# Splitting the RMS-norm square root into its own scheduled piece, with new spacing in the agenda and in the closing norms

A Trainium2 kernel in raw Bass, reviewed for correctness before it was run.

## The reference

~~~python
import jax, jax.numpy as jnp
from jax import lax
import numpy as np
D_MODEL = 1024
BATCH = 1
SEQ = 512
DEPTH = 2
DEC_BATCH = 8
DEC_SEQ = 1
PAST_LEN = 1024
PAGE_SIZE = 128
N_EVEN = (DEPTH + 1) // 2
N_ODD = DEPTH // 2
D_CONV = D_MODEL // 2
CONV_W = 3
N_HEADS_B = 8
HEAD_DIM_B = (D_MODEL // 2) // N_HEADS_B
D_ATT = N_HEADS_B * HEAD_DIM_B
DILATED_PAIRS = ((128, 1), (512, 4), (2048, 16))
WINDOW_MAX = max(w for w, _ in DILATED_PAIRS)
ATT_BLOCK = 128
NEG_INF = -1e30
POOL_WINDOWS = (2, 4, 8, 16)
POOL_GROUP = D_MODEL // len(POOL_WINDOWS)
POOL_STATE = max(POOL_WINDOWS) - 1
PEER_HEADS = 8
PEER_QDIM = 256
PEER_HALF = PEER_QDIM // 2
N_KEYS = 128
N_EXPERTS = N_KEYS * N_KEYS
PEER_TOPK = 16
PEER_CHUNK = 256
NORM_EPS = 1e-6
kernel_name = 'hybrid_conv_dilated_pool_peer_step'
def rms_norm(x, g):
    x32 = x.astype(jnp.float32)
    r = lax.rsqrt(jnp.mean(x32 * x32, axis=-1, keepdims=True) + NORM_EPS)
    return (x32 * r).astype(x.dtype) * g
def split_projection(h, w_in):
    p = h @ w_in
    cuts = [D_CONV, 2 * D_CONV, 3 * D_CONV, 3 * D_CONV + D_ATT, 3 * D_CONV + 2 * D_ATT]
    return jnp.split(p, cuts, axis=-1)
def gated_short_conv(gate_b, u_hist, conv_w):
    T = gate_b.shape[1]
    y = conv_w[0] * u_hist[:, 0:T]
    for i in range(1, CONV_W):
        y = y + conv_w[i] * u_hist[:, i:i + T]
    return gate_b * y
def to_heads(t):
    return t.reshape(t.shape[0], t.shape[1], N_HEADS_B, HEAD_DIM_B)
def dilated_branch_prompt(q, k, v, window, dil):
    b, S, H, hd = q.shape
    n_back = window // dil
    L = S // dil
    nb = -(-L // ATT_BLOCK)
    pad_end = nb * ATT_BLOCK - L
    def residues(t):
        return t.reshape(b, L, dil, H, hd).transpose(0, 2, 1, 3, 4).reshape(b * dil, L, H, hd)
    qb = jnp.pad(residues(q), ((0, 0), (0, pad_end), (0, 0), (0, 0))).reshape(b * dil, nb, ATT_BLOCK, H, hd)
    def band(t):
        tb = jnp.pad(residues(t), ((0, 0), (ATT_BLOCK, pad_end), (0, 0), (0, 0)))
        tb = tb.reshape(b * dil, nb + 1, ATT_BLOCK, H, hd)
        return jnp.concatenate([tb[:, :-1], tb[:, 1:]], axis=2)
    kb, vb = band(k), band(v)
    s = jnp.einsum('bnqhd,bnkhd->bnhqk', qb, kb)
    qi = jnp.arange(ATT_BLOCK)[:, None]
    ki = jnp.arange(2 * ATT_BLOCK)[None, :]
    dist = qi + ATT_BLOCK - ki
    key_pos = (jnp.arange(nb) * ATT_BLOCK - ATT_BLOCK)[:, None, None] + ki[None]
    mask = ((dist >= 0) & (dist <= n_back))[None] & (key_pos >= 0)
    s = jnp.where(mask[None, :, None], s, NEG_INF)
    m = jnp.max(s, axis=-1, keepdims=True)
    p = jnp.exp(s - m)
    den = jnp.sum(p, axis=-1)
    o = jnp.einsum('bnhqk,bnkhd->bnqhd', p, vb) / den.transpose(0, 1, 3, 2)[..., None]
    lse = (m[..., 0] + jnp.log(den)).transpose(0, 1, 3, 2)
    o = o.reshape(b * dil, nb * ATT_BLOCK, H, hd)[:, :L]
    lse = lse.reshape(b * dil, nb * ATT_BLOCK, H)[:, :L]
    o = o.reshape(b, dil, L, H, hd).transpose(0, 2, 1, 3, 4).reshape(b, S, H, hd)
    lse = lse.reshape(b, dil, L, H).transpose(0, 2, 1, 3).reshape(b, S, H)
    return o, lse
def dilated_branch_sample(q, k_all, v_all, window, dil, wb):
    T = q.shape[1]
    n_back = window // dil
    idx = wb + jnp.arange(T)[:, None] - jnp.arange(n_back + 1)[None, :] * dil
    valid = idx >= 0
    idx = jnp.maximum(idx, 0)
    kg = k_all[:, idx]
    vg = v_all[:, idx]
    s = jnp.einsum('bthd,btjhd->bhtj', q, kg)
    s = jnp.where(valid[None, None], s, NEG_INF)
    m = jnp.max(s, axis=-1, keepdims=True)
    p = jnp.exp(s - m)
    den = jnp.sum(p, axis=-1)
    o = jnp.einsum('bhtj,btjhd->bthd', p, vg) / den.transpose(0, 2, 1)[..., None]
    lse = (m[..., 0] + jnp.log(den)).transpose(0, 2, 1)
    return o, lse
def combine_branches(branches):
    o = jnp.stack([br[0] for br in branches])
    lse = jnp.stack([br[1] for br in branches])
    wts = jax.nn.softmax(lse, axis=0)
    return jnp.sum(wts[..., None] * o, axis=0)
def even_mixer_prompt(h, w_in, conv_w, w_out):
    b, S, _ = h.shape
    gate_b, gate_c, xv, q, k, v = split_projection(h, w_in)
    u_hist = jnp.pad(gate_c * xv, ((0, 0), (CONV_W - 1, 0), (0, 0)))
    y_a = gated_short_conv(gate_b, u_hist, conv_w)
    q, k, v = to_heads(q), to_heads(k), to_heads(v)
    qf = q.astype(jnp.float32) * HEAD_DIM_B ** -0.5
    kf, vf = k.astype(jnp.float32), v.astype(jnp.float32)
    y_b = combine_branches([dilated_branch_prompt(qf, kf, vf, w, d) for w, d in DILATED_PAIRS])
    y_b = y_b.reshape(b, S, D_ATT).astype(h.dtype)
    out = jnp.concatenate([y_a, y_b], axis=-1) @ w_out
    wb = min(WINDOW_MAX, S)
    return out, u_hist[:, -(CONV_W - 1):], k[:, S - wb:], v[:, S - wb:]
def even_mixer_sample(h, conv_state, k_state, v_state, w_in, conv_w, w_out):
    b, T, _ = h.shape
    gate_b, gate_c, xv, q, k, v = split_projection(h, w_in)
    u_hist = jnp.concatenate([conv_state.astype(h.dtype), gate_c * xv], axis=1)
    y_a = gated_short_conv(gate_b, u_hist, conv_w)
    q, k, v = to_heads(q), to_heads(k), to_heads(v)
    wb = k_state.shape[1]
    k_all = jnp.concatenate([k_state.astype(h.dtype), k], axis=1)
    v_all = jnp.concatenate([v_state.astype(h.dtype), v], axis=1)
    qf = q.astype(jnp.float32) * HEAD_DIM_B ** -0.5
    kf, vf = k_all.astype(jnp.float32), v_all.astype(jnp.float32)
    y_b = combine_branches([dilated_branch_sample(qf, kf, vf, w, d, wb) for w, d in DILATED_PAIRS])
    y_b = y_b.reshape(b, T, D_ATT).astype(h.dtype)
    out = jnp.concatenate([y_a, y_b], axis=-1) @ w_out
    return out, u_hist[:, -(CONV_W - 1):], k_all[:, -wb:], v_all[:, -wb:]
def pool_mix(u, pool_w, pool_b, pool_scale, n_out):
    b, L, _ = u.shape
    u32 = u.astype(jnp.float32)
    csum = jnp.concatenate([jnp.zeros_like(u32[:, :1]), jnp.cumsum(u32, axis=1)], axis=1)
    rows = jnp.arange(1, L + 1, dtype=jnp.float32)
    groups = []
    for g, w in enumerate(POOL_WINDOWS):
        c = csum[:, :, g * POOL_GROUP:(g + 1) * POOL_GROUP]
        lagged = jnp.pad(c[:, :L + 1 - w], ((0, 0), (w - 1, 0), (0, 0)))
        mean = (c[:, 1:] - lagged) / jnp.minimum(rows, w)[None, :, None]
        groups.append(mean - u32[:, :, g * POOL_GROUP:(g + 1) * POOL_GROUP])
    y = jnp.stack(groups, axis=2)[:, L - n_out:].astype(u.dtype)
    y = jnp.einsum('btgc,gcd->btgd', y, pool_w) + pool_b
    return y.reshape(b, n_out, D_MODEL) * pool_scale
def peer_ffn(h, wq, subkeys, u_tab, v_tab):
    b, T, D = h.shape
    n = b * T
    chunk = min(PEER_CHUNK, n)
    n_chunks = -(-n // chunk)
    hc = jnp.pad(h.reshape(n, D), ((0, n_chunks * chunk - n), (0, 0))).reshape(n_chunks, chunk, D)
    sk = subkeys.astype(jnp.float32)
    def retrieve(hb):
        q = (hb @ wq).astype(jnp.float32).reshape(chunk, PEER_HEADS, 2, PEER_HALF)
        s = jnp.einsum('nhcd,hckd->nhck', q, sk)
        sv, si = lax.top_k(s, PEER_TOPK)
        cand = (sv[:, :, 0, :, None] + sv[:, :, 1, None, :]).reshape(chunk, PEER_HEADS, PEER_TOPK * PEER_TOPK)
        cs, ci = lax.top_k(cand, PEER_TOPK)
        i1 = jnp.take_along_axis(si[:, :, 0], ci // PEER_TOPK, axis=-1)
        i2 = jnp.take_along_axis(si[:, :, 1], ci % PEER_TOPK, axis=-1)
        expert = i1 * N_KEYS + i2
        g = jax.nn.softmax(cs, axis=-1)
        act = jax.nn.gelu(jnp.einsum('nd,nhkd->nhk', hb, u_tab[expert]).astype(jnp.float32), approximate=False)
        return jnp.einsum('nhk,nhkd->nd', (g * act).astype(hb.dtype), v_tab[expert])
    out = lax.map(retrieve, hc)
    return out.reshape(n_chunks * chunk, D)[:n].reshape(b, T, D)
def setup_inputs(seed: int = 0) -> dict:
    key = jax.random.key(seed)
    ks = jax.random.split(key, 20)
    f32 = jnp.float32
    wb = min(WINDOW_MAX, PAST_LEN)
    def nrm(k, shape, scale):
        return jax.random.normal(k, shape, f32) * scale
    return {
        'x_prompt': nrm(ks[0], (BATCH, SEQ, D_MODEL), 1.0),
        'x_sample': nrm(ks[1], (DEC_BATCH, DEC_SEQ, D_MODEL), 1.0),
        'state_conv': nrm(ks[2], (N_EVEN, DEC_BATCH, CONV_W - 1, D_CONV), 1.0),
        'state_win_k': nrm(ks[3], (N_EVEN, DEC_BATCH, wb, N_HEADS_B, HEAD_DIM_B), 1.0),
        'state_win_v': nrm(ks[4], (N_EVEN, DEC_BATCH, wb, N_HEADS_B, HEAD_DIM_B), 1.0),
        'state_pool': nrm(ks[5], (N_ODD, DEC_BATCH, POOL_STATE, D_MODEL), 1.0),
        'norm_mix': 1.0 + nrm(ks[6], (DEPTH, D_MODEL), 0.1),
        'w_in_ab': nrm(ks[7], (N_EVEN, D_MODEL, 3 * D_CONV + 3 * D_ATT), D_MODEL ** -0.5),
        'conv_w': nrm(ks[8], (N_EVEN, CONV_W, D_CONV), 0.5),
        'w_out_ab': nrm(ks[9], (N_EVEN, D_CONV + D_ATT, D_MODEL), (D_CONV + D_ATT) ** -0.5),
        'pool_w': nrm(ks[10], (N_ODD, len(POOL_WINDOWS), POOL_GROUP, POOL_GROUP), POOL_GROUP ** -0.5),
        'pool_b': nrm(ks[11], (N_ODD, len(POOL_WINDOWS), POOL_GROUP), 0.01),
        'pool_scale': 1.0 + nrm(ks[12], (N_ODD, D_MODEL), 0.1),
        'norm_ffn': 1.0 + nrm(ks[13], (DEPTH, D_MODEL), 0.1),
        'peer_wq': nrm(ks[14], (DEPTH, D_MODEL, PEER_HEADS * PEER_QDIM), D_MODEL ** -0.5),
        'peer_subkeys': nrm(ks[15], (DEPTH, PEER_HEADS, 2, N_KEYS, PEER_HALF), PEER_HALF ** -0.5),
        'peer_u': nrm(ks[16], (DEPTH, N_EXPERTS, D_MODEL), D_MODEL ** -0.5),
        'peer_v': nrm(ks[17], (DEPTH, N_EXPERTS, D_MODEL), 0.2),
        'norm_final': 1.0 + nrm(ks[18], (D_MODEL,), 0.1),
    }
def reference(x_prompt, x_sample, state_conv, state_win_k, state_win_v, state_pool,
              norm_mix, w_in_ab, conv_w, w_out_ab, pool_w, pool_b, pool_scale,
              norm_ffn, peer_wq, peer_subkeys, peer_u, peer_v, norm_final):
    xp, xs = x_prompt, x_sample
    conv_p, conv_s, wk_p, wk_s, wv_p, wv_s, pool_p, pool_s = [], [], [], [], [], [], [], []
    for l in range(DEPTH):
        hp = rms_norm(xp, norm_mix[l])
        hs = rms_norm(xs, norm_mix[l])
        if l % 2 == 0:
            e = l // 2
            op, cp, kp, vp = even_mixer_prompt(hp, w_in_ab[e], conv_w[e], w_out_ab[e])
            osm, cs, ksm, vsm = even_mixer_sample(hs, state_conv[e], state_win_k[e], state_win_v[e],
                                                  w_in_ab[e], conv_w[e], w_out_ab[e])
            conv_p.append(cp); conv_s.append(cs)
            wk_p.append(kp); wk_s.append(ksm)
            wv_p.append(vp); wv_s.append(vsm)
        else:
            o = l // 2
            op = pool_mix(hp, pool_w[o], pool_b[o], pool_scale[o], hp.shape[1])
            pool_p.append(hp[:, -POOL_STATE:])
            hcat = jnp.concatenate([state_pool[o].astype(hs.dtype), hs], axis=1)
            osm = pool_mix(hcat, pool_w[o], pool_b[o], pool_scale[o], hs.shape[1])
            pool_s.append(hcat[:, -POOL_STATE:])
        xp = xp + op
        xs = xs + osm
        xp = xp + peer_ffn(rms_norm(xp, norm_ffn[l]), peer_wq[l], peer_subkeys[l], peer_u[l], peer_v[l])
        xs = xs + peer_ffn(rms_norm(xs, norm_ffn[l]), peer_wq[l], peer_subkeys[l], peer_u[l], peer_v[l])
    y_prompt = rms_norm(xp, norm_final)
    y_sample = rms_norm(xs, norm_final)
    return (y_prompt, y_sample, jnp.stack(conv_p), jnp.stack(conv_s), jnp.stack(wk_p), jnp.stack(wk_s),
            jnp.stack(wv_p), jnp.stack(wv_s), jnp.stack(pool_p), jnp.stack(pool_s))
_drawn_inputs = setup_inputs
def setup_inputs(seed=0):
    import zlib
    import numpy as np
    out = dict(_drawn_inputs(seed))
    spreads = {}
    factors = {'pool_b': 6.141}
    for name, (base, spread) in spreads.items():
        noise = np.random.default_rng([zlib.crc32(name.encode()), seed]).standard_normal(out[name].shape)
        drawn = base * np.exp(spread * noise) if base else spread * noise
        out[name] = __import__('jax').numpy.asarray(drawn.astype(out[name].dtype))
    for name, factor in factors.items():
        out[name] = (out[name] * factor).astype(out[name].dtype)
    return out
~~~

## The kernel before

This version passed the check below.

Parts that the change does not touch are left out, as marked.

~~~python
import concourse.bass as bass
from concourse import mybir
from concourse.alu_op_type import AluOpType as ALU
from contextlib import ExitStack
import math
f32 = mybir.dt.float32
u32 = mybir.dt.uint32
i32 = mybir.dt.int32
ACT = mybir.ActivationFunctionType
AX = mybir.AxisListType
P = 128
D = 1024
KD = D // P
SEQ = 512
T = SEQ // P
B = 8
L = 2
NH = 8
HD = 64
DA = NH * HD
CA = DA // P
PAST = 1024
PH = 8
HC = 2 * PH
NK = 128
NE = NK * NK
TOP = 16
EPS = 1e-6
NEG = -1e30
LOWEST = -3.0e38
POOL_W = (2, 4, 8, 16)
NG = len(POOL_W)
GW = D // NG
PS = max(POOL_W) - 1
WC = P
NW = 3
NW_FIRST = 6
BT = T // 2
BN = BT * P
HT_N = BN + B
NB = 5
ACC_BANKS = (6, 4)
SLOTS = 8
ROW = 2 * D
DVE_LAG = 3
ADD_AT = 3
LEAD = 6
RUN = 3
RUNS = 3
COPIED = 112 * RUN * RUNS
DIAGS = 4
SETS = 4
PAIRS = TOP // 2
LOW = PH * B
OLDER, OLDEST = 96, 32
NKV = 4
NS = 2 * P + 1
TASKS = T * PH + 1
NORMS = ((1, 2, 0), (1, 2, 0), (3, 4), (3, 4), (1, 2), (1, 2), (3, 4, 0), (3, 4, 0), (1,), (2,), (3,), (4,), (0,))
FINAL = 8
GAINS = range(2, FINAL)
GROW = 32
def has_sample(l, b):
    return (l, b) in ((0, 0), (1, 1))
REPEATED = ((1, 0), (1, 1))
OUTPUTS_AT = {9: (0,), 10: (1, 2), 11: (3, 4), 12: (5,), 13: (6,), 14: (7,)}
def whole_pieces(l, b):
    out = []
    e = 4 * l + 2 * b
    def norm(e):
        if e in GAINS:
            out.append((("gain", e), 1.5))
        out.extend([(("squares", e), 2), (("normed", e), 2)])
    def transposed(e):
        for j in range(BT):
            for half in range(2):
                out.append((("hT", e, j, half), 1))
        if has_sample(l, b):
            out.append((("hT", e, "s", 0), 1))
    norm(e)
    if (l, b) == (0, 0):
        transposed(e)
        out.append((("small",), 1))
        for kind in "qk":
            for c in range(CA):
                out.append((("p", b, kind, c), 2.8))
        for c in range(CA):
            out.append((("p", b, "v", c), 2.8))
        for j in range(BT):
            out.append((("kn", b, j), 1))
        out.append((("own",), 1))
        for j in range(BT):
            out.append((("vn", b, j), 1))
        out.append((("vs",), 1))
        for kind in ("attend", -1), ("exp", 0), ("count", 0):
            out.append(((kind[0], b, kind[1]), 1))
        gated = [("p", b, kind, c) for kind in "cxb" for c in range(CA)]
        for m in range(BT * NH + 1):
            out.append((("attend", b, m), 0.9))
            out.append((("exp", b, m + 1), 0.9))
            if m == 8:
                out.append((("scored_sample",), 1))
                out.append((("tails", b), 1))
            if m < 12:
                out.append((gated[m], 2.8))
            out.append((("count", b, m + 1), 0.9))
            if m < 8:
                out.append((("qrep", m), 1))
            elif m == 8:
                out.append((("weighed",), 0))
            else:
                if m == 9:
                    out.append((("weights",), 1))
                for n in OUTPUTS_AT.get(m, ()):
                    out.append((("so", n), 1))
                if m == BT * NH - 1:
                    out.append((("masked",), 1))
                if m == BT * NH:
                    out.append((("gathered",), 1))
        for c in range(KD):
            out.append((("wo", b, c), 2.8))
            if c in (4, KD - 1):
                for j in (*range(BT), "s"):
# ... lines 124 to 150 left out
    else:
# ... lines 152 to 159 left out
        if b == 1:
            out.extend([(("pl", b, BT, 0), 2), (("pl", b, BT, 1), 2)])
        out.append((("mixed", b), 2))
    if b == 0:
# ... lines 164 to 169 left out
    for hc in range(0, together, 2):
        out.extend([(("q", l, b, hc + 1), 2.8), (("sc", l, b, hc), 0.2), (("sc", l, b, hc + 1), 0.2),
                    (("q", l, b, hc + 2), 2.8)])
    for hc in range(together, HC):
        if hc == 4 and (l, b) in REPEATED:
            out.append((("rep", b), 1.5))
        if hc + 1 < HC:
            out.append((("q", l, b, hc + 1), 2.8))
        out.append((("sc", l, b, hc), 0.2))
    out.append((("scored", l, b), 1))
    return out
def pieces(l, b):
    out = []
    for piece, n in whole_pieces(l, b):
        if piece[0] in ("p", "wo", "q"):
            out.append((("half", *piece), n / 2))
            n /= 2
        out.append((piece, n))
    return out
EARLY = 4
def opening():
    todo = pieces(0, 0)
    n = [piece for piece, _ in todo].index(("sc", 0, 0, EARLY - 1)) + 1
    return [piece for piece, _ in todo[:n]], todo[n:]
AHEAD = TOP // 2
HALF = TOP // 2
def searched_at(task):
    return (task - 1) * TOP - AHEAD
def agenda():
    found = {}
    def spread(todo, start, end):
        scale = (end - start) / sum(n for _, n in todo)
        at = float(start)
        for piece, n in todo:
            found.setdefault(math.floor(at), []).append(piece)
            at += n * scale
    spread(opening()[1], -LEAD, 2.5 * TOP)
    for l, b, start, queries, end in ((0, 1, 2.5 * TOP, 12.8 * TOP, 19.8 * TOP), (1, 0, 20 * TOP, 28 * TOP, 33.8 * TOP),
                                      (1, 1, 34 * TOP, 44 * TOP, 51 * TOP)):
        todo = pieces(l, b)
        n = [piece for piece, _ in todo].index(("q", l, b, 0))
        spread(todo[:n], start, queries)
        spread(todo[n:], queries, end)
    for at, todo in found.items():
        for piece in todo:
            if piece[0] == "sc":
                l, b, hc = piece[1:]
                assert at + DVE_LAG < searched_at(l * TASKS + b * BT * PH + hc // 2), piece
    return found
AGENDA = agenda()
def closing():
    found = {}
    for t in range(T):
        task = min(TASKS + (t + 1) * PH + 1, L * TASKS - 1)
        found[task, 8] = [("squares", FINAL + t)]
        found[task, 12] = [("normed", FINAL + t)]
    return found
CLOSING = closing()
def is_sample(tau):
    return tau % TASKS == T * PH
def steps(tau):
    return PAIRS if is_sample(tau) else TOP
def first(tau):
    return tau * TOP - tau // TASKS * (TOP - PAIRS)
def places(tau, k):
    n = TOP // steps(tau)
    return range(k * n, (k + 1) * n)
def jobs_of(piece):
    kind = piece[0]
    if kind in ("hT", "p", "v", "kn", "vn", "vs", "wo", "wt", "skT", "pp", "pps", "pl", "q", "sc"):
        return [piece]
    if kind == "small":
        return [("conv_state",), ("conv_w",)]
    if kind == "own":
        return [("kns",), ("qns",)]
    if kind == "tails":
        return [("us",)] if piece[1] == 0 else [("utail",)]
    if kind == "attend":
        b, m = piece[1:]
        out = []
        if m + 1 < BT * NH:
            out.append(("s", b, m + 1))
        if 0 <= m < BT * NH:
            out.append(("pT", b, m))
        if m >= 1 and (m - 1) % NH == NH - 1:
            out.append(("yT", b, (m - 1) // NH))
        return out
    if kind == "qrep":
        return [piece]
    if kind in ("rep", "gain"):
        return [(kind, piece[1], half) for half in range(2)]
    if kind == "scored_sample":
        return [("ssT",)]
    if kind == "weights":
        return [("spT",)]
    return []
def all_pieces():
    return [piece for l in range(L) for b in range(2) for piece, _ in pieces(l, b)]
def chunk_list():
    return [piece for piece in all_pieces() if piece[0] in ("p", "v", "wo", "q")]
def chunk_homes():
    chunks = chunk_list()
    cut = chunks.index(("q", 0, 0, 0))
    last, homes, after = {}, [], {}
    for n in range(len(chunks)):
        usable = range(NW_FIRST if n < cut else NW)
# ... lines 276 to 291 left out
def build(nc, x_prompt, x_sample, state_conv, state_win_k, state_win_v, state_pool, norm_mix, w_in_ab,
# ... lines 293 to 295 left out
    JOBS = psum_jobs()
    ctx = ExitStack()
    with ctx:
        def sb(name, shape, dt=f32):
            return ctx.enter_context(nc.sbuf_tensor(name, shape, dt))
        def sem(name):
            return ctx.enter_context(nc.semaphore(name))
        X = sb("X", [P, T + 1, D])
        H = sb("H", [P, (T + 1) * D])
        Hv = H[:, :].rearrange("p (s d) -> p s d", d=D)
        HT = sb("HT", [P, KD, HT_N])
        SC = sb("SC", [P, T * HC * NK + 2 * NK])
        RING = sb("RING", [P, SLOTS * ROW])
        WCH = sb("WCH", [P, NW, KD, WC])
        KT = sb("KT", [P, CA, SEQ])
        VN = sb("VN", [P, T, DA])
        YT = sb("YT", [P, KD, HT_N])
        SKT = sb("SKT", [P, HC, NK])
        G = sb("G", [P, D])
        ident = sb("ident", [P, P])
        COUNT = sb("COUNT", [P, T, P])
        MASKED = sb("MASKED", [P, T, P])
        POOL_CUR = sb("POOL_CUR", [P, NG, P])
        POOL_PREV = sb("POOL_PREV", [P, NG, P])
        POOL_FIRST = sb("POOL_FIRST", [P, NG, P])
        POOL_STATE_M = sb("POOL_STATE_M", [P, NG, B])
        POOL_NEW_M = sb("POOL_NEW_M", [P, NG, B])
# ... lines 323 to 339 left out
        W = sb("W", [P, 4 * 2 * NK])
# ... lines 341 to 362 left out
        KV = 2 * DA
# ... lines 364 to 373 left out
        SPT = SPT_all.rearrange("p (t n) -> p t n", t=2)[:, :, 0:B * B * NH].rearrange("p t (b n) -> p t b n", b=B)
# ... lines 375 to 402 left out
        UW = BN + 2
# ... lines 404 to 408 left out
        Y = SC[:, o:o + 2 * DA].rearrange("p (a n) -> p a n", a=2)
        S = H[:, 3 * D:4 * D].rearrange("p (a n) -> p a n", a=2)
        PT = H[:, 4 * D:5 * D].rearrange("p (a n) -> p a n", a=2)
# ... lines 412 to 429 left out
        POOL_STEPS = 8 + 5 * NG
# ... lines 431 to 433 left out
        SP_ = SC[:, o:o + NS]
        o += NS
        assert o <= T * HC * NK
        CHUNKS = chunk_list()
        HOMES, AFTER = chunk_homes()
        PSUM = ctx.enter_context(nc.psum_tensor("PSUM", [P, 8, 512], f32))
# ... lines 440 to 499 left out
        def wait_emptied(eng, name):
            b, use = JOBS[name]
            eng.wait_ge(bank_emptied[b], use + 1)
        def task(l, i, h):
            return l * TASKS + i * PH + h
        def sample_task(l):
# ... lines 506 to 520 left out
        def _(sp):
# ... lines 522 to 537 left out
            def load_norm(e):
                if e:
                    sp.wait_ge(rows_normed, rows_by(e - 1))
                src = norm_final.unsqueeze(0) if e == FINAL else (norm_ffn if e % 2 else norm_mix)[e // 4:e // 4 + 1, :]
                if e in GAINS:
                    sp.dma_start(G[GROW:GROW + 1, :], src).then_inc(g_loaded, 16)
                else:
                    sp.dma_start(G[:], src.to_broadcast([P, D])).then_inc(g_loaded, 16)
            def load_kv(n):
# ... lines 547 to 555 left out
                sp.dma_start(kv[OLDER:P, a, 1, :], cache[0, b, 0:PAST - 4 * P, :].rearrange("(r s) n -> r s n", s=16)[:, 0, :]).then_inc(kv_loaded[a], 16)
            def front(piece):
                kind = piece[0]
                if piece in CHUNKS and CHUNKS.index(piece) in AFTER:
                    wait_full(sp, piece)
                    load_chunk(AFTER[CHUNKS.index(piece)])
                if kind == "normed":
                    load_norm(piece[1] + 1)
                if kind == "v" and piece[2] == CA - 1:
# ... lines 565 to 603 left out
                if kind == "sc" and has_sample(*piece[1:3]) and piece[3] % 2 == 1:
                    h = piece[3] // 2
                    wait_emptied(sp, piece)
                    for at in (0, LOW):
                        sp.dma_start(sc64[at + h * B:at + (h + 1) * B, :], sc_s[0:B, h % 2, :, :].rearrange("p c k -> p (c k)")).then_inc(sample_moved[h % 2], 16)
                if piece == ("squares", 4):
                    wait_emptied(sp, ("yT", 1, BT - 1))
                    wait_full(sp, ("q", 0, 1, HC - 1))
# ... lines 612 to 615 left out
                    sp.dma_start(pbias, pool_b.rearrange("o g n -> o (g n)").to_broadcast([P, D])).then_inc(pool_loaded, 16)
                if piece == ("squares", 6):
                    wait_full(sp, ("q", 1, 0, HC - 1))
                    sp.dma_start(pstate[0:B * PS, :], state_pool[0].rearrange("b j n -> (b j) n")).then_inc(state_loaded, 16)
                if piece == ("normed", 6):
                    sp.dma_start(pool_prompt[0, 0, :, :], Hv[P - PS:P, T, :]).then_inc(pool_stored, 16)
                    sp.dma_start(pool_sample[0, :, PS - 1, :], Hv[0:B, 0, :]).then_inc(pool_stored, 16)
# ... lines 623 to 631 left out
            for piece in all_pieces():
                front(piece)
            for t in range(T):
                sp.wait_ge(rows_normed, rows_by(FINAL + t))
                store(y_prompt[0, t * P:(t + 1) * P, :], Hv[:, t + 1, :])
            sp.wait_ge(rows_normed, rows_by(FINAL + T))
            store(y_sample.rearrange("b s d -> (b s) d"), Hv[0:B, 0, :])
            sp.wait_ge(stored, stores[0])
# ... lines 640 to 704 left out
        def _(pe):
# ... lines 706 to 860 left out
            def repeat_rows(l):
                if l == 0:
                    pe.wait_ge(repeat_ready, 1)
                    pe.wait_ge(dot_done, first(task(0, BT + 1, 0)))
                for half in range(2):
                    out = open_bank(("rep", l, half))
                    close_bank(nc.tensor.matmul(out[:, :], repeat, Hv[0:B, 0, half * 512:(half + 1) * 512],
                                                start=True, stop=True), ("rep", l, half))
            def front(piece):
                opens = piece[0] == "half"
                piece = piece[1:] if opens else piece
# ... lines 872 to 1004 left out
            def front_at(tau, k):
                for place in places(tau, k):
                    for piece in AGENDA.get(tau * TOP + place, ()):
                        front(piece)
            pe.wait_ge(pool_consts, 2)
            for piece in opening()[0]:
                front(piece)
            for at in range(-LEAD, 0):
                for piece in AGENDA.get(at, ()):
                    front(piece)
            for l in range(L):
                for i in range(T):
                    n = unit(l, i)
                    wait_accumulator(n)
                    for h in range(PH):
                        for k in range(TOP):
                            accumulate(n, task(l, i, h), k, P, h == 0, h == PH - 1)
                            front_at(task(l, i, h), k)
                n = unit(l, T)
                wait_accumulator(n)
                for k in range(PAIRS):
                    accumulate(n, sample_task(l), k, B, True, True)
                    front_at(sample_task(l), k)
            assert len(opened) == len(JOBS)
        @block.scalar
        def _(act):
            def copy_out(name, out, src, scale=1.0):
                wait_full(act, name)
                emptied(nc.scalar.activation(out, src, ACT.Copy, scale=scale), name)
            def wide(name, n=4, width=P):
                return bank(name)[:, 0:n * width].rearrange("p (c n) -> p c n", c=n)
            def two_tiles(piece, n=P):
                return bank(piece)[:, 0:BT * n].rearrange("p (t n) -> p t n", t=BT)
            def attend(b, m):
                n = BT * NH
                if m >= 1:
                    w = (b * BT + (m - 1) // NH + 1) * P
                    if m >= 3:
                        act.wait_ge(y_done, b * n + m - 2)
                    copy_out(("pT", b, m - 1), PT[:, (m - 1) % 2, 0:w], bank(("pT", b, m - 1))[:, 0:w])
                if (m >= 2 and (m - 2) % NH == NH - 1) or m == n:
                    j = (m - 2) // NH
                    copy_out(("yT", b, j), YT[:, CA:2 * CA, j * P:(j + 1) * P], wide(("yT", b, j)))
            def exponentials(b, m):
                w = (b * BT + m // NH + 1) * P
                act.wait_ge(max_ready, b * BT * NH + m + 1)
                nc.scalar.activation(S[:, m % 2, 0:w], S[:, m % 2, 0:w], ACT.Exp,
                                     bias=negm[:, m % 2:m % 2 + 1]).then_inc(exp_ready, 1)
            def front(piece):
                kind = piece[0]
                if kind == "squares":
                    act.wait_ge(squares_ready, piece[1] + 1)
                    nc.scalar.activation(rstd[:], ss[:], ACT.Sqrt).then_inc(root_ready, 1)
                if kind == "hT":
                    e, j, half = piece[1:]
                    if j == "s":
                        copy_out(piece, HT[:, :, BN:HT_N], wide(piece, KD, B))
                    else:
                        copy_out(piece, HT[:, 4 * half:4 * half + 4, j * P:(j + 1) * P], wide(piece))
                if kind == "skT":
                    copy_out(piece, SKT[:, 4 * piece[2]:4 * piece[2] + 4, :], wide(piece))
                if kind == "p" and piece[2] in "cqk":
                    b, k, c = piece[1:]
                    big, small, scale = {"c": (uT[:, c, 2:UW], c_s, 1.0), "q": (qT[:, c, :], qT_s, HD ** -0.5),
                                         "k": (KT[:, c, b * BN:(b + 1) * BN], kT_s, 1.0)}[k]
                    wait_full(act, piece)
                    last = nc.scalar.activation(big, bank(piece)[:, 0:BN], ACT.Copy, scale=scale)
                    if b == 0:
                        last = nc.scalar.activation(small[:, c, :], bank(piece)[:, BN:HT_N], ACT.Copy, scale=scale)
                    emptied(last, piece)
                if kind == "v":
                    b, c = piece[1:]
                    cols = slice(c * P, (c + 1) * P)
                    copy_out(piece, VN[:, b * BT:(b + 1) * BT, cols], two_tiles(piece))
                if kind == "p" and piece[2] == "v":
                    copy_out(piece, vT[:, piece[3], :], bank(piece)[:, 0:HT_N])
                if kind == "vn":
                    copy_out(piece, VN[:, piece[2], :], bank(piece))
                if kind == "vs":
                    copy_out(piece, v_s[0:B, :], bank(piece)[0:B, :])
                if kind == "wo":
                    w = HT_N if piece[1] == 0 else BN
                    copy_out(piece, HT[:, piece[2], 0:w], bank(piece)[:, 0:w])
                if kind == "kn":
                    t = piece[1] * BT + piece[2]
                    copy_out(piece, Y[:, t % 2, :], bank(piece))
                if kind == "own":
                    copy_out(("kns",), k_s[0:B, :], bank(("kns",))[0:B, :])
                    copy_out(("qns",), q_s[0:B, :], bank(("qns",))[0:B, :])
                if piece == ("tails", 0):
                    copy_out(("us",), unew[0:B, :], bank(("us",))[0:B, :])
                if piece == ("tails", 1):
                    copy_out(("utail",), utail[0:2, :], bank(("utail",))[0:2, :])
                if kind == "attend":
                    attend(*piece[1:])
                if kind == "exp" and piece[2] < BT * NH:
                    exponentials(*piece[1:])
                if kind == "scored_sample":
                    act.wait_ge(smax_ready, 1)
                    nc.scalar.activation(SP_[0:B * NH, :], bank(("ssT",))[0:B * NH, 0:NS], ACT.Exp,
                                         bias=snegm[0:B * NH, 0:1]).then_inc(sexp_ready, 1)
# ... lines 1106 to 1115 left out
                    for half in range(2):
                        name = ("rep", piece[1], half)
                        copy_out(name, hrep[piece[1]][:, half * 512:(half + 1) * 512], bank(name))
                if kind == "q":
                    l, b, hc = piece[1:]
                    if hc >= 2:
                        wait_full(act, ("sc", l, b, hc - 2))
                    w = HT_N if has_sample(l, b) else BN
                    copy_out(piece, qp[:, hc % 2, 0:w], bank(piece)[:, 0:w])
            def gates(par, tau):
                act.wait_ge(cs_ready, tau + 1)
                nc.scalar.activation(ex[:, par, :], cs[:, par, :], ACT.Exp, bias=ncs[:, par:par + 1],
                                     accum_out=exsum[:, par:par + 1]).then_inc(gates_exp, 1)
            chained = [0]
            def chain(ins):
                chained[0] += 1
                ins.then_inc(act_chain, 1)
                act.wait_ge(act_chain, chained[0])
            def diagonal(tau, k):
                use, st = first(tau) + k, tau % SETS
                column = slice(k, k + 1)
                selector, n = (sel_b[:], B) if is_sample(tau) else (ident[:], P)
                weight = pex[:, column] if is_sample(tau) else ex[:, st, column]
                if k == 0:
                    act.wait_ge(weights_ready, tau + 1)
                act.wait_ge(dot_done, use + 1)
                chain(nc.scalar.activation(act_h[:, st, column], dots[:, st, column], ACT.Gelu))
                chain(nc.scalar.activation(gate[:, st, column], act_h[:, st, column], ACT.Copy, scale=weight))
                if use >= DIAGS:
                    act.wait_ge(v_freed, use - DIAGS + 1)
                nc.scalar.activation(diag[:, use % DIAGS, 0:n], selector, ACT.Copy,
                                     scale=gate[:, st, column]).then_inc(diag_ready, 1)
            def between(tau, place):
                if place == 2 and tau + 1 < L * TASKS:
                    gates((tau + 1) % SETS, tau + 1)
                for piece in CLOSING.get((tau, place), ()):
                    front(piece)
                for piece in AGENDA.get(tau * TOP + place - 1, ()):
                    front(piece)
            for piece in opening()[0]:
                front(piece)
            gates(0, 0)
            for at in range(-LEAD, -1):
                for piece in AGENDA.get(at, ()):
                    front(piece)
            for tau in range(L * TASKS):
                for k in range(steps(tau)):
                    diagonal(tau, k)
                    for place in places(tau, k):
                        between(tau, place)
            front(("squares", FINAL + T))
        @block.vector
        def _(dve):
            chain = {"n": 0}
            def step(ins):
                chain["n"] += 1
                ins.then_inc(dve_chain, 1)
                dve.wait_ge(dve_chain, chain["n"])
            V = nc.vector
            def squares(e):
                for s in NORMS[e]:
                    n = P if s else B
                    chain["n"] += 1
                    V.tensor_tensor_reduce(out=Hv[0:n, s, :], in0=X[0:n, s, :], in1=X[0:n, s, :], scale=1.0,
                                           scalar=0.0, op0=ALU.mult, op1=ALU.add,
                                           accum_out=ss[0:n, s:s + 1]).then_inc(dve_chain, 1)
                dve.wait_ge(dve_chain, chain["n"])
                V.tensor_scalar(ss[:], ss[:], 1.0 / D, EPS, ALU.mult, ALU.add).then_inc(squares_ready, 1)
            def normed_rows(e):
                dve.wait_ge(root_ready, e + 1)
                step(V.reciprocal(rstd[:], rstd[:]))
                if e in GAINS:
                    for half in range(2):
                        wait_emptied(dve, ("gain", e, half))
                else:
                    dve.wait_ge(g_loaded, 16 * (min(e, FINAL) + 1))
                for s in NORMS[e]:
                    n = P if s else B
                    V.scalar_tensor_tensor(out=Hv[0:n, s, :], in0=X[0:n, s, :], scalar=rstd[0:n, s:s + 1],
                                           in1=G[0:n, :], op0=ALU.mult, op1=ALU.mult).then_inc(rows_normed, 1)
            V.memset(X[:, 0, :], 0.0).then_inc(consts, 1)
            dve.wait_ge(consts, 1)
            step(V.memset(ones_row, 1.0))
            step(V.memset(ss[:], 1.0))
            step(V.memset(ones[:], 1.0))
            step(V.memset(sc64[:], 0.0))
            dve.wait_ge(x_loaded, 16 * (BT + 1))
            squares(0)
            normed_rows(0)
            dve.wait_ge(pool_consts, 2)
            V.tensor_copy(sel[0:B, :, :], ident[0:B, 0:B].unsqueeze(2).to_broadcast([B, B, P])).then_inc(sel_ready, 1)
            step(V.tensor_reduce(sel_b[:], ident[:].rearrange("p (h b) -> p b h", b=B),
                                 AX.X, ALU.add))
            step(V.tensor_reduce(by_sample, ident[0:B * NH, 0:B * NH].rearrange("p (b h) -> p b h", b=B),
                                 AX.X, ALU.add))
            def attention_consts():
                dve.wait_ge(pool_consts, 5)
                t0 = S[:, 0, :].rearrange("p (a b) -> p a b", a=T)
                t1 = S[:, 1, :].rearrange("p (a b) -> p a b", a=T)
                t2 = PT[:, 0, :].rearrange("p (a b) -> p a b", a=T)
                ti = PT[:, 1, :].rearrange("p (a b) -> p a b", a=T).bitcast(i32)
# ... lines 1217 to 1343 left out
            def sample_maximum():
                R = B * NH
# ... lines 1346 to 1348 left out
            def sample_probs():
                R = B * NH
# ... lines 1351 to 1357 left out
            def sample_weights():
                R = B * NH
# ... lines 1360 to 1397 left out
            def key_scores(l, b, hc):
# ... lines 1399 to 1407 left out
                emptied(last, piece)
            def front(piece):
                kind = piece[0]
                if kind == "squares":
                    if piece[1] == 2:
                        dve.wait_ge(x2_loaded, 16 * BT)
                    if piece[1] == 3:
                        dve.wait_ge(tail_stored, 16)
                    if piece[1] == 7:
                        dve.wait_ge(pool_stored, 32)
                    if piece[1] >= FINAL:
                        dve.wait_ge(acc_added, unit(1, piece[1] - FINAL) + 1)
                    squares(piece[1])
                if kind == "normed":
                    normed_rows(piece[1])
                if kind == "small":
# ... lines 1424 to 1516 left out
                                       accum_out=dots[:, tau % SETS, k:k + 1]).then_inc(dot_done, 1)
            def pairs(ap, low):
                return ap.rearrange("p (j two) -> p j two", two=2)[0:LOW, :, 0] if low else \
                    ap.rearrange("p (j two) -> p j two", two=2)[LOW:P, :, 1]
            def weigh(tau):
                st = tau % SETS
                total = rsum[:, tau % 2:tau % 2 + 1]
                dve.wait_ge(gates_exp, tau + 1)
                step(V.reciprocal(total, exsum[:, st:st + 1]))
                if is_sample(tau):
                    V.tensor_scalar(pex[0:LOW, :], pairs(ex[:, st, :], True), total[0:LOW, :], None, ALU.mult)
                    last = V.tensor_scalar(pex[LOW:P, :], pairs(ex[:, st, :], False), total[LOW:P, :], None, ALU.mult)
                else:
                    last = V.tensor_scalar(ex[:, st, :], ex[:, st, :], total, None, ALU.mult)
                last.then_inc(weights_ready, 1)
            Xf = X[:, :, :].rearrange("p s d -> p (s d)")
            def add_unit(n):
                l, i = divmod(n, T + 1)
                tau, at, m = (sample_task(l), 0, B) if i == T else (task(l, i, PH - 1), (i + 1) * D, P)
                dve.wait_ge(v_freed, first(tau) + steps(tau))
                for half in range(2):
                    out = Xf[0:m, at + half * 512:at + half * 512 + 512]
                    last = V.tensor_tensor(out, PSUM[0:m, accumulator(n) + half, :], out, ALU.add)
                last.then_inc(acc_added, 1)
            NT = 2 * NK
            def search_step(at):
                n, part = divmod(at, TOP)
                l, place = divmod(n, TASKS)
                if n >= L * TASKS:
                    return
                if part == 0:
                    if place == T * PH:
                        sample_placed(l)
                    elif place % (BT * PH) < PH:
                        h = place % PH
                        wait_emptied(dve, ("sc", l, place // (BT * PH), 2 * h))
                if part == 3 and place < T * PH and place % (BT * PH) < PH:
                    wait_emptied(dve, ("sc", l, place // (BT * PH), 2 * (place % PH) + 1))
                search(part, SC[:, place * NT:(place + 1) * NT], n % SETS, l * NE, place == T * PH)
            def between(tau, k):
                l, place = divmod(tau, TASKS)
                if k == ADD_AT and tau and place % PH == 0:
                    add_unit(unit(l, place // PH) - 1)
                if k == 10 and tau + 1 < L * TASKS:
                    weigh(tau + 1)
                search_step((tau + 1) * TOP + k + AHEAD)
                for piece in AGENDA.get(tau * TOP + k - DVE_LAG, ()):
                    front(piece)
                for piece in CLOSING.get((tau, k), ()):
                    front(piece)
            for piece in opening()[0][2:]:
                front(piece)
                if piece == ("sc", 0, 0, 0):
                    for at in range(3):
                        search_step(at)
                if piece == ("sc", 0, 0, 1):
                    for j in range(4):
                        wait_emptied(dve, ("skT", 0, j))
                    dve.wait_ge(own_stored, 48)
                    dve.sem_inc(ring_cleared, 1)
                    for at in range(3, TOP):
                        search_step(at)
            for at in range(TOP, TOP + AHEAD):
                search_step(at)
            weigh(0)
            for at in range(-LEAD, -DVE_LAG):
                for piece in AGENDA.get(at, ()):
                    front(piece)
            for l in range(L):
                for i in range(T):
                    for h in range(PH):
                        for k in range(TOP):
                            product(task(l, i, h), Hv[:, i + 1, :], k)
                            between(task(l, i, h), k)
                tau = sample_task(l)
                for half in range(2):
                    wait_emptied(dve, ("rep", l, half))
                for k in range(PAIRS):
                    product(tau, hrep[l], k)
                    for place in places(tau, k):
                        between(tau, place)
            add_unit(unit(1, T))
            dve.wait_ge(acc_added, unit(1, T + 1))
            squares(FINAL + T)
            normed_rows(FINAL + T)
_INS = ["x_prompt", "x_sample", "state_conv", "state_win_k", "state_win_v", "state_pool", "norm_mix", "w_in_ab",
        "conv_w", "w_out_ab", "pool_w", "pool_b", "pool_scale", "norm_ffn", "peer_wq", "peer_subkeys", "peer_uv",
        "norm_final"]
_OUTS = [("y_prompt", (1, SEQ, D)), ("y_sample", (B, 1, D)), ("conv_prompt", (1, 1, 2, DA)),
         ("conv_sample", (1, B, 2, DA)), ("win_k_prompt", (1, SEQ, DA)), ("win_k_sample", (1, B, PAST, DA)),
         ("win_v_prompt", (1, SEQ, DA)), ("win_v_sample", (1, B, PAST, DA)),
         ("pool_prompt", (1, 1, PS, D)), ("pool_sample", (1, B, PS, D))]
def kernel(**inputs):
    import numpy as _np
    import concourse.bacc as _bacc
    from concourse.bass_utils import run_bass_kernel_spmd as _run
    nc = _bacc.Bacc("TRN2", target_bir_lowering=False, num_devices=1, dynamic_dma_scratch_size=8192)
    arrays, args = {}, []
    for name in _INS:
        if name == "peer_uv":
            a = _np.concatenate([inputs["peer_u"], inputs["peer_v"]], axis=-1)
# ... lines 1618 to 1628 left out
        args.append(nc.dram_tensor(f"in_{name}", a.shape, mybir.dt.from_np(a.dtype), kind="ExternalInput").ap())
    for name, shape in _OUTS:
        args.append(nc.dram_tensor(f"out_{name}", shape, f32, kind="ExternalOutput").ap())
# ... lines 1632 to 1640 left out
~~~

## The change

Each norm was scheduled as a "squares" piece and a "normed" piece, and ScalarE took its square root at the "squares" position. It therefore sat waiting for VectorE, which runs the same agenda a few places later. The change adds a "root" piece between the two and gives "squares" a larger weight, so ScalarE reaches the root only when the sums should be ready and keeps producing diagonals in between. The closing norms, the final norm and VectorE's skip over the opening pieces are adapted to the extra piece.

~~~diff
--- before.py
+++ after.py
@@ -69,9 +69,9 @@
     e = 4 * l + 2 * b
     def norm(e):
         if e in GAINS:
             out.append((("gain", e), 1.5))
-        out.extend([(("squares", e), 2), (("normed", e), 2)])
+        out.extend([(("squares", e), 6), (("root", e), 2), (("normed", e), 2)])
     def transposed(e):
         for j in range(BT):
             for half in range(2):
                 out.append((("hT", e, j, half), 1))
@@ -221,8 +221,9 @@
     found = {}
     for t in range(T):
         task = min(TASKS + (t + 1) * PH + 1, L * TASKS - 1)
         found[task, 8] = [("squares", FINAL + t)]
+        found[task, 11] = [("root", FINAL + t)]
         found[task, 12] = [("normed", FINAL + t)]
     return found
 CLOSING = closing()
 def is_sample(tau):
@@ -1051,9 +1052,9 @@
                 nc.scalar.activation(S[:, m % 2, 0:w], S[:, m % 2, 0:w], ACT.Exp,
                                      bias=negm[:, m % 2:m % 2 + 1]).then_inc(exp_ready, 1)
             def front(piece):
                 kind = piece[0]
-                if kind == "squares":
+                if kind == "root":
                     act.wait_ge(squares_ready, piece[1] + 1)
                     nc.scalar.activation(rstd[:], ss[:], ACT.Sqrt).then_inc(root_ready, 1)
                 if kind == "hT":
                     e, j, half = piece[1:]
@@ -1162,9 +1163,9 @@
                 for k in range(steps(tau)):
                     diagonal(tau, k)
                     for place in places(tau, k):
                         between(tau, place)
-            front(("squares", FINAL + T))
+            front(("root", FINAL + T))
         @block.vector
         def _(dve):
             chain = {"n": 0}
             def step(ins):
@@ -1563,9 +1564,9 @@
                 for piece in AGENDA.get(tau * TOP + k - DVE_LAG, ()):
                     front(piece)
                 for piece in CLOSING.get((tau, k), ()):
                     front(piece)
-            for piece in opening()[0][2:]:
+            for piece in opening()[0][3:]:
                 front(piece)
                 if piece == ("sc", 0, 0, 0):
                     for at in range(3):
                         search_step(at)
~~~

## The check

The check is the build for the chip, then a run in the instruction-level simulator with its race detector on. The run must end, and the outputs must be finite and agree with the reference within bounds. The ways it can end:

A. it passes
B. a data race: two accesses to the same memory (SBUF, PSUM or DRAM) that nothing orders, a PSUM bank conflict among them
C. a semaphore race: a wait that different increments can meet, or an increment or clear that is not ordered with a wait and can change what the wait sees
D. deadlock or hang: instructions wait on each other for ever, whether the build finds the cycle, the simulator stops, or the run times out
E. NaN or inf turns up in an output or on the way
F. wrong values: finite, but they differ from the reference by more than the check allows
G. a read of memory that was never written or still holds another tile's data, or an access out of bounds
H. the build refuses the kernel: no space, an operand or instruction that the hardware rules do not allow, or a check of the builder such as low-precision accumulation
I. the chip stops the program with an error

## The review, before the run

**Counts.** `squares_ready` and `root_ready` still rise once per norm: e = 0..7 from the agenda, 8..11 from `CLOSING`, and 12 from `front(("root", FINAL + T))`. Norm 0 has no gain, so the opening starts with squares, root, normed. `opening()[0][3:]` skips exactly the norm VectorE has already done. Safe.

**Jobs, banks, chunks.** "root" falls through `jobs_of` and is not a chunk. The order of the other pieces is unchanged, so bank uses and weight homes stay. The `sc` assertion concerns pieces after `("q", l, b, 0)`, whose spread is unchanged. Safe.

**Deadlock.** In closing, ScalarE takes the root at place 11, after `diagonal(tau, 11)`. VectorE waits for it at place 12, with that product already issued. In the sample task 65, place 11 follows step 5 and place 12 follows step 6. Agenda roots run on ScalarE at key+1 and normed on VectorE at key+3, so the root comes first. Safe.

**`ss` and `rstd`.** Both are single buffers.
- ScalarE reads all of `ss` in `nc.scalar.activation(rstd[:], ss[:], ACT.Sqrt)`.
- The next `squares` overwrites `ss` on VectorE with no wait of its own on ScalarE.
- What protects `ss` is that `normed_rows(e)`, with `dve.wait_ge(root_ready, e + 1)`, precedes `squares(e + 1)` in VectorE order.

Within the agenda this holds by list order. Norm 8 comes from `CLOSING`, at a fixed place, while norm 7 floats with the weights. That pair deserves the least trust.

**Norm 7 against norm 8.**
- Closing `squares(8)` is at task 33+8+1 = 42, place 8, which is slot 680. VectorE handles agenda key 677 just before it, so `normed(7)` needs a key of at most 677.
- Part (1,1) before its queries is spread over 34·16 = 544 to 44·16 = 704.
- After `normed(7)` starts come its own 2, five hT pieces (5) and the half q (1.5), so its key is floor(704 − 8.5·scale).
- Of the new weights, 2·11.5 are for the norms, 4 for the sample `pl`, 2 for `mixed`, 5 for hT and 1.5 for the half q, 35.5 in all.
- If the tile `pl` pieces have the same weight 2, they add 8. If four `pp` pieces are at about 2 and one `pps` at 1, they add 9. The total is then about 52.5 and the scale about 3.05.
- The key is then floor(678.1) = 678, so VectorE runs `normed(7)` at slot 681, after `squares(8)`.
- On the same estimate, before the change the total was about 40.5 and the scale about 3.95. The key was then 670, well clear.

The crossover is a total of about 52.3. The `pp`, `pps` and tile `pl` weights are not shown, so the margin is thin either way.

**If the order flips.** On this estimate `root(7)` lies at key 672, which is ScalarE slot 673. `squares(8)` writes `ss[:, 1]` and then rescales all of `ss`, having waited for no later ScalarE event. The eight-slot ring plausibly orders product 680 only after diagonal 672, which is before `root(7)`. `gates_exp` is next waited on at place 10, slot 682. So the ScalarE read and the VectorE write of `ss` are unordered.

In simulated time the root would normally be finished, so values would probably be right. On this estimate `root(8)`, at place 11, follows product 683 and hence the reads of `rstd` in `normed(7)`. The race detector would be the first to object.

**Other reuse.** `squares(8)` scribbles on `Hv[:, 1, :]`, whose layer-1 products ended at task 40. Norm 6 starts after slot 544, later than the sample add at slot 531. `G` is guarded by `rows_normed`, `g_loaded` and the gain banks. Numerics are unchanged: `ss` starts at 1.0 and stays positive.

Chances: A 40%, B 48%, C 2%, D 5%, E 1%, F 2%, G 1%, H 1%, I 0%.

Forecast: B

## The result

The version failed with a data race.

~~~text
RaceCondition: Single-core race (core 0)
WRITE(ss) without proper synchronization with prior op READ(ss) which is Activation instruction #2300, but this WRITE is only synchronized with Activation instructions through #2286.
Prior Instruction I-16161 : ACT Activation wait:S[squares_ready]>=8 out=[dt.float32@rstd_set:[[5, 128], [1, 5]]] in=[dt.float32@ss_set:[[5, 128], [1, 5]], 0, 1, 0] func=ActivationFunctionType.Sqrt  update:S[root_ready]++1
Current Instruction I-23711 : DVE TENSOR_TENSOR_REDUCE wait:S[acc_added]>=6 out=[dt.float32@H_set+1024:[[5120, 128], [1, 1024]], dt.float32@ss_set+1:[[5, 128], [1, 1]]] in=[dt.float32@X_set+1024:[[5120, 128], [1, 1024]], dt.float32@X_set+1024:[[5120, 128], [1, 1024]], 0, 1] isa_opcode=174 verify=True op_name=TENSOR_TENSOR_REDUCE rd1_en=True subdim=0 shape=CustomDveShape.TTSS imm2=0.0 row=1 perf_max=0 stateful=False 
~~~

## The repair

A later version passed the same check. Against the failing version:

~~~diff
--- before.py
+++ after.py
@@ -214,19 +214,19 @@
         for piece in todo:
             if piece[0] == "sc":
                 l, b, hc = piece[1:]
                 assert at + DVE_LAG < searched_at(l * TASKS + b * BT * PH + hc // 2), piece
     return found
 AGENDA = agenda()
 def closing():
     found = {}
     for t in range(T):
-        task = min(TASKS + (t + 1) * PH + 1, L * TASKS - 1)
+        task = min(TASKS + (t + 1) * PH + 3, L * TASKS - 1)
         found[task, 8] = [("squares", FINAL + t)]
         found[task, 11] = [("root", FINAL + t)]
         found[task, 12] = [("normed", FINAL + t)]
     return found
 CLOSING = closing()
 def is_sample(tau):
     return tau % TASKS == T * PH
 def steps(tau):
     return PAIRS if is_sample(tau) else TOP
~~~

## Why

The fault is an ordering on `ss` that was never written as a wait of its own, and the new weights broke it.

The tool's prior instruction is ScalarE's `Sqrt` with `wait:S[squares_ready]>=8`. Under `act.wait_ge(squares_ready, piece[1] + 1)` that is e = 7.

The current instruction is a `TENSOR_TENSOR_REDUCE` whose accumulator goes to `ss_set+1`, behind `wait:S[acc_added]>=6`. By `l, i = divmod(n, T + 1)`, unit 5 is layer 1, tile 0. So this is `squares(FINAL + 0)`, norm 8, whose `NORMS` entry is `(1,)`.

`squares` has no wait on ScalarE. The wait meant to order it after the previous root is `dve.wait_ge(root_ready, e + 1)` in `normed_rows` of the previous norm. Had `normed_rows(7)` come earlier in VectorE's program, this write would have followed that `Sqrt`. The message therefore shows that `squares(8)` was issued before `normed_rows(7)`.

**The arithmetic.** Norm 8 has a fixed place: task 33 + 8 + 1 = 42, place 8, slot 680. In that slot VectorE first runs agenda key 677, then the `CLOSING` pieces. So `normed(7)` needs key 677 or less.

Norm 7 floats in `spread(todo[:n], start, queries)` for (1, 1), over slots 544 to 704. If 8.5 units of weight remain from its start, its key is floor(704 − 8.5·160/W), with W the total weight. It passes 677 once W exceeds about 52.3.

The change raised each norm from 4 to 10 units, so W grew by 12 for norms 6 and 7. A larger W shrinks the scale and pushes pieces near the end of the interval towards 704. With the review's estimate of W the key moved from 670 to 678. On that estimate VectorE then runs `normed(7)` at slot 681, one slot too late.

**The repair.** Its single line, `task = min(TASKS + (t + 1) * PH + 3, L * TASKS - 1)`, moves norm 8 to task 44, place 8, slot 712. Every key of that spread lies below 704, and VectorE runs a key three slots later, so `normed(7)` is at slot 706 at the latest. This holds whatever the left-out weights are.

`normed_rows(7)` and its `root_ready` wait then stand before `squares(8)` in VectorE's own order. That cures the fault rather than silencing the check. The same line moves tile 1 from task 50 to 52 and tile 2 from 58 to 60. Tile 3 stays clamped at task 65. None of those had this conflict, since the agenda's norms are finished by slot 706.

The "root" pieces themselves, the skip `opening()[0][3:]`, `front(("root", FINAL + T))` and the closing root at place 11 remain in the version that passed, so none of them had to change.

**Not settled.** Pool weights in (1, 1) are left out, so W is known only to lie above the crossover, provided the tail after `normed(7)` is as assumed. The text does not say which earlier wait gave "through #2286". Whether any output value would have been wrong is not shown.

## On a chip

It could do harm on a chip: after the reported write, `squares(8)` also rescales all of `ss` by `1.0 / D`, and if ScalarE's root for norm 7 were still pending it would take columns 3, 4 and 0 scaled down twice, making those rows about 32 times too large. This rests on the code and on the Trainium skill's architecture page, which says that engines run independently and that unsynchronised access to the same memory is a real hazard. On the review's estimate of W the root comes about seven slots earlier, so the values may usually be right; no run shows it.

## The review in hindsight

The review was right, and named the exact pair. The deciding step was to ask what protects `ss`, to find only `root_ready` inside `normed_rows`, and then to compare a floating norm with a fixed one: "`normed(7)` needs a key of at most 677". The crossover at a total weight of about 52.3 showed that the added 12 units could be enough to matter, even with some weights unseen.

One supporting guess is not confirmed. The review took VectorE's product 680 to be ordered "only after diagonal 672". The tool says the write was ordered through #2286 while the root is #2300, but does not say which diagonal that is. The conclusion does not depend on it: the last ordered ScalarE instruction is before the root either way.

## What to carry to other kernels

When a schedule mixes pieces spread by weight with pieces at fixed places, any change of weight can swap their order, so recompute the latest floating piece against the earliest fixed one that shares a buffer. For a single buffer used in turn, ask which wait protects the next write; if it sits in another piece, that piece must come first in program order for every weight. A bound that does not depend on the weights, such as placing the fixed piece after the end of the spread, is safer than a margin of a few slots.
